# A change to a kernel

A Trainium2 kernel in Tile for eight cores. Each change is traced through the code before it is run; then its result is given, and at the end why.

## The inputs

From the reference program:

~~~python
D_MODEL = 1024
BATCH = 1
SEQ = 1024
DEPTH = 2
MEM_LEN = 256
EPS = 1e-6
Q_BLOCK = 128
A_HEADS = 8
A_QK_DIM = 64
A_V_DIM = 2 * A_QK_DIM
A_WIDTH = A_HEADS * A_V_DIM
B_WIDTH = D_MODEL // 2
CONV_W = 3
C_HEADS = 12
C_DIM = 128
C_WIDTH = C_HEADS * C_DIM
X_HEADS = 4
X_DIM = 128
X_WIDTH = X_HEADS * X_DIM
EVEN_MIX = A_WIDTH + B_WIDTH + X_WIDTH
ODD_MIX = C_WIDTH + X_WIDTH
EVEN_IN = 4 * A_WIDTH + 4 * B_WIDTH + 2 * X_WIDTH
ODD_IN = 4 * C_WIDTH + C_HEADS + 2 * X_WIDTH
kernel_name = "hybrid_diffattn_shortconv_fox_memxattn"
_drawn_inputs = setup_float32
def setup_float32(seed: int = 0) -> dict:
    key = jax.random.key(0)
    ks = jax.random.split(key, 32)
    it = iter(range(32))
    ne = (DEPTH + 1) // 2
    no = DEPTH // 2
    def nrm(shape, scale):
        return scale * jax.random.normal(ks[next(it)], shape, jnp.float32)
    def gain(shape):
        return 1.0 + 0.02 * jax.random.normal(ks[next(it)], shape, jnp.float32)
    return {
        "x": nrm((BATCH, SEQ, D_MODEL), 1.0),
        "mem": nrm((BATCH, MEM_LEN, D_MODEL), 1.0),
        "e_norm_g": gain((ne, D_MODEL)),
        "e_w_in": nrm((ne, D_MODEL, EVEN_IN), D_MODEL ** -0.5),
        "e_w_out": nrm((ne, EVEN_MIX, D_MODEL), EVEN_MIX ** -0.5),
        "e_a_q_norm_g": gain((ne, A_QK_DIM)),
        "e_a_k_norm_g": gain((ne, A_QK_DIM)),
        "e_a_lambda": nrm((ne, 4, A_QK_DIM), 0.1),
        "e_a_out_norm_g": gain((ne, A_V_DIM)),
        "e_b_conv_w": nrm((ne, CONV_W, B_WIDTH), CONV_W ** -0.5),
        "e_b_conv_b": nrm((ne, B_WIDTH), 0.02),
        "e_x_q_norm_g": gain((ne, X_DIM)),
        "e_x_k_norm_g": gain((ne, X_DIM)),
        "e_mem_norm_g": gain((ne, D_MODEL)),
        "e_w_mem_kv": nrm((ne, D_MODEL, 2 * X_WIDTH), D_MODEL ** -0.5),
        "o_norm_g": gain((no, D_MODEL)),
        "o_w_in": nrm((no, D_MODEL, ODD_IN), D_MODEL ** -0.5),
        "o_w_out": nrm((no, ODD_MIX, D_MODEL), ODD_MIX ** -0.5),
        "o_c_q_norm_g": gain((no, C_DIM)),
        "o_c_k_norm_g": gain((no, C_DIM)),
        "o_c_forget_b": 3.0 + nrm((no, C_HEADS), 0.5),
        "o_x_q_norm_g": gain((no, X_DIM)),
        "o_x_k_norm_g": gain((no, X_DIM)),
        "o_mem_norm_g": gain((no, D_MODEL)),
        "o_w_mem_kv": nrm((no, D_MODEL, 2 * X_WIDTH), D_MODEL ** -0.5),
    }
def setup_float32(seed=0):
    import zlib
    import numpy as np
    out = dict(_drawn_inputs(seed))
    spreads = {}
    factors = {'e_norm_g': 3.353,
     'e_a_q_norm_g': 8.0,
     'e_a_k_norm_g': 8.0,
     'e_a_out_norm_g': 8.0,
     'e_b_conv_b': 8.0,
     'e_x_q_norm_g': 8.0,
     'e_x_k_norm_g': 8.0,
     'e_mem_norm_g': 8.0,
     'o_norm_g': 8.0,
     'o_c_q_norm_g': 8.0,
     'o_c_k_norm_g': 8.0,
     'o_x_q_norm_g': 8.0,
     'o_x_k_norm_g': 8.0,
     'o_mem_norm_g': 8.0}
    for name, (base, spread) in spreads.items():
        noise = np.random.default_rng([zlib.crc32(name.encode()), seed]).standard_normal(out[name].shape)
        drawn = base * np.exp(spread * noise) if base else spread * noise
        out[name] = __import__('jax').numpy.asarray(drawn.astype(out[name].dtype))
    for name, factor in factors.items():
        out[name] = (out[name] * factor).astype(out[name].dtype)
    return out
def setup_inputs():
    return {k: jnp.asarray(v).astype(jnp.bfloat16) for k, v in setup_float32(0).items()}
~~~

## The kernel

This version passes the check below. Parts that the changes do not touch are left out, as marked.

~~~python
import contextlib
import math
import concourse.bass as bass
from concourse import mybir
F32 = mybir.dt.float32
F16 = mybir.dt.float16
BF16 = mybir.dt.bfloat16
ALU = mybir.AluOpType
ACT = mybir.ActivationFunctionType
AX = mybir.AxisListType
GROUPS = [list(range(8))]
EPS = 1e-6
# ... lines 13 to 20 left out
def run(tasks):
    tasks = sorted(tasks, key=lambda a: a[0])
# ... lines 23 to 27 left out
        for gen in active:
# ... lines 29 to 35 left out
def kernel(tc, ins, outs):
    nc = tc.nc
    out = outs[0]
    pid_s = nc.sync.partition_id()
# ... lines 40 to 42 left out
    par_s, pair_s = pid_s % 2, pid_s // 2
    par_p = pid_p % 2
    v, s, g, pe = nc.vector, nc.scalar, nc.gpsimd, nc.tensor
    x, mem = ins["x"], ins["mem"]
    with contextlib.ExitStack() as st:
        cp = st.enter_context(tc.sbuf_pool(name="cp", bufs=1))
        wp = st.enter_context(tc.sbuf_pool(name="wp", bufs=1))
        w2 = st.enter_context(tc.sbuf_pool(name="w2", bufs=2))
        w3 = st.enter_context(tc.sbuf_pool(name="w3", bufs=3))
        pS = st.enter_context(tc.psum_pool(name="pS", bufs=2))
        pP = st.enter_context(tc.psum_pool(name="pP", bufs=2))
        pT = st.enter_context(tc.psum_pool(name="pT", bufs=2))
# ... lines 55 to 58 left out
        def tps(dt=F16):
            return pT.tile([128, 1024 if dt != F32 else 512], dt, name="tps")
        def colload(dst, src, off, k0=0, k1=8):
            nc.sync.dma_start(out=dst, in_=src[128 * k0:128 * k1, bass.ds(off, 128)].rearrange("(k p) c -> p k c", p=128))
        xt, memt = [None] * 8, [None] * 2
        W0c = wp.tile([128, 8, 1024], F16, name="W0c", tag="W0c")
        W0 = W0c[:, :, 0:512]
        Wc = W0c[:, :, 512:1024].rearrange("p k (b c) -> p k b c", b=4)
        Wx = wp.tile([128, 8, 256], F16, name="Wx", tag="Wx")
        Wm = [wp.tile([128, 8, 256], F16, name="Wm0", tag="Wm"), None]
        WO0 = wp.tile([128, 16, 1024], BF16, name="WO0", tag="WO")
        xs = wp.tile([128, 1024], BF16, name="xs")
        W1 = wp.tile([128, 8, 768], BF16, name="W1")
        W1s = wp.tile([128, 8, 512], BF16, name="W1s")
        Wf = wp.tile([128, 8, 12], BF16, name="Wf")
        wi0, wi1 = ins["e_w_in"][0], ins["o_w_in"][0]
        def xtile(name):
            return wp.tile([128, 1024], BF16, name=name, tag="xt", bufs=4)
        def loadx(t):
            xt[t] = xtile(f"xt{t}")
            nc.sync.dma_start(out=xt[t][:], in_=x[0, 128 * t:128 * (t + 1), :])
        prow = cp.tile([64, 128], BF16, name="prow")
        prows = {}
        def row(name, src, r, n=1):
            prows[name] = r
            return lambda: nc.sync.dma_start(out=prow[r:r + n, 0:src.shape[-1]], in_=src)
        small = []
        for i_, (nm, key) in enumerate((("ge", "e_norm_g"), ("gme", "e_mem_norm_g"), ("gmo", "o_mem_norm_g"), ("go", "o_norm_g"))):
            small.append(row(nm, ins[key][0].rearrange("(k p) -> k p", p=128), 8 * i_, 8))
        aq = ins["e_a_q_norm_g"][0:1, :]
        ak = ins["e_a_k_norm_g"][0:1, :]
# ... lines 90 to 93 left out
        for i_, (nm, key) in enumerate((("exq", "e_x_q_norm_g"), ("exk", "e_x_k_norm_g"), ("ocq", "o_c_q_norm_g"),
                                        ("ock", "o_c_k_norm_g"), ("oxq", "o_x_q_norm_g"), ("oxk", "o_x_k_norm_g"))):
            small.append(row(nm, ins[key][0:1, :], 34 + i_))
        prows["cw"], prows["cb"] = 40, 43
        small.append(lambda: nc.sync.dma_start(out=prow[40:43, :], in_=ins["e_b_conv_w"][0][:, bass.ds(pair_s * 128, 128)]))
        small.append(lambda: nc.sync.dma_start(out=prow[43:44, :], in_=ins["e_b_conv_b"][0:1, bass.ds(pair_s * 128, 128)]))
# ... lines 100 to 102 left out
        small.append(lambda: nc.sync.dma_start(out=gout[:], in_=ins["e_a_out_norm_g"][0].partition_broadcast(128)))
        small.append(lambda: nc.sync.dma_start(out=lamr[:], in_=ins["e_a_lambda"][0].rearrange("a d -> (a d)").partition_broadcast(128)))
        small.append(lambda: nc.sync.dma_start(out=fb[:], in_=ins["o_c_forget_b"][0].partition_broadcast(128)))
        def some(n):
            for _ in range(n):
                if small:
                    small.pop(0)()
        v.memset(prow[:], 0.0)
        loadx(0)
        some(1)
        for b in range(4):
            colload(W0[:, :, 128 * b:128 * (b + 1)].bitcast(BF16), wi0, pid_s * 128 + 1024 * b)
            some(2)
        for t in (1, 2):
            loadx(t)
            some(3)
        for t in range(2):
            memt[t] = xtile(f"memt{t}")
            nc.sync.dma_start(out=memt[t][:], in_=mem[0, 128 * t:128 * (t + 1), :])
            some(3)
        for b in range(2):
            colload(Wm[0][:, :, 128 * b:128 * (b + 1)].bitcast(BF16), ins["e_w_mem_kv"][0], pair_s * 128 + 512 * b)
            loadx(3 + b)
        for b in range(2):
            colload(Wx[:, :, 128 * b:128 * (b + 1)].bitcast(BF16), wi0, pair_s * 128 + 6144 + 512 * b)
            some(2)
        loadx(5)
        for b in (1, 0, 2, 3):
            colload(Wc[:, :, b, :].bitcast(BF16), wi0, pair_s * 128 + 4096 + 512 * b)
            if b in (0, 2):
                loadx(6 if b == 0 else 7)
        some(99)
        for h in range(2):
            for e in range(2):
                nc.sync.dma_start(
                    out=xs[64 * h + 32 * e:64 * h + 32 * e + 32, :],
                    in_=x[0, bass.ds(512 * h + 128 * e + (pid_s // 4) * 256 + (pid_s % 4) * 32, 32), :])
        for a in range(4):
            nc.sync.dma_start(
                out=WO0[:, 4 * a:4 * a + 4, :],
                in_=ins["e_w_out"][0][512 * a:512 * a + 512, :].rearrange("(k p) c -> p k c", p=128))
        def gate(dst, src):
            g.tensor_copy(out=dst, in_=src)
        hA = pair_s * 384 + par_s * 256
        hB = pair_s * 384 + 128
        def load_W1(src):
            nc_off = [hA, hA + 1536, hB + 1536, hA + 3072, hB + 3072, hA + 4608]
            gate(Wf[0:1, 0, 0:1], src)
            nc.sync.dma_start(out=Wf[:], in_=wi1[:, 6144:6156].rearrange("(k p) c -> p k c", p=128))
            for i, off in enumerate(nc_off):
                gate(W1[0:1, 0, 128 * i:128 * i + 1], src)
                colload(W1[:, :, 128 * i:128 * (i + 1)], wi1, off)
        def load_W1s(src):
            for i, off in enumerate([hB, pair_s * 128 + 6156, hB + 4608, pair_s * 128 + 6668]):
                gate(W1s[0:1, 0, 128 * i:128 * i + 1], src)
                colload(W1s[:, :, 128 * i:128 * (i + 1)], wi1, off)
            Wm[1] = wp.tile([128, 8, 256], F16, name="Wm1", tag="Wm")
            for b in range(2):
                d = Wm[1][:, :, 128 * b:128 * (b + 1)].bitcast(BF16)
                gate(d[0:1, 0, 0:1], src)
                colload(d, ins["o_w_mem_kv"][0], pair_s * 128 + 512 * b)
        ones16 = cp.tile([128, 128], F16, name="ones16")
        g.memset(ones16[:], 1.0)
        id16 = cp.tile([128, 128], F16, name="id16")
        g.affine_select(out=id16[:], in_=ones16[:], compare_op=ALU.is_equal, fill=0.0, base=0,
                        pattern=[[-1, 128]], channel_multiplier=1)
        idb = cp.tile([128, 128], BF16, name="idb")
        g.tensor_copy(out=idb[:], in_=id16[:])
        nhalf = cp.tile([128, 8], F32, name="nhalf")
        g.memset(nhalf[:], -0.5)
        def rstd(dst, src, n):
            w_ = dst.shape[1]
# ... lines 175 to 183 stand in the diff
            s.activation(out=jk[0:p], in_=src, func=ACT.Square, accum_out=ss[0:p])
            rstd(ss[0:p], ss[0:p], 1024)
            yield None
            un = w2.tile([128, 1024], F16, name="un")
            v.tensor_scalar(out=un[0:p], in0=src, scalar1=ss[0:p], scalar2=None, op0=ALU.mult)
            yield un
        v.memset(uT[0][:, :, 0:2], 0.0)
        zb = cp.tile([128, 256], BF16, name="zb")
        g.memset(zb[:], 0.0)
        cmask = cp.tile([128, 128], BF16, name="cmask")
        g.affine_select(out=cmask[:], in_=zb[:, 0:128], compare_op=ALU.is_ge, fill=NEG, base=0,
                        pattern=[[-1, 128]], channel_multiplier=1)
        sl8 = cp.tile([128, 8], F32, name="sl8")
        for h in range(8):
# ... lines 198 to 212 stand in the diff
        ge, gme, gmo, go = (pcol[:, 8 * i_:8 * i_ + 8] for i_ in range(4))
        def pcols(a, b):
            tp = tps(BF16)
            pe.transpose(tp[:, 0:64], prow[:], idb[0:64, 0:64])
            v.tensor_copy(out=pcol[:, a:b], in_=tp[:, a:b])
        def prod(name, a, b, c):
            t_ = cp.tile([128, 1], F32, name=name)
            v.tensor_scalar(out=t_[:], in0=pcol[:, prows[a]:prows[a] + 1], scalar1=pcol[:, prows[b]:prows[b] + 1], scalar2=c,
                            op0=ALU.mult, op1=ALU.mult)
            return t_
        def params():
            P["gA0"] = prod("gA0", "aqg", "akg", 0.125)
        def params1():
            goutf = cp.tile([128, 128], F32, name="goutf")
            v.tensor_scalar(out=goutf[:], in0=gout[:], scalar1=(1.0 - lam_init) * 0.5, scalar2=None, op0=ALU.mult)
            P["goutf"] = goutf
            lp = cp.tile([128, 2, 64], F32, name="lp")
            lam4 = lamr[:].rearrange("p (a d) -> p a d", a=4)
            v.tensor_tensor(out=lp[:], in0=lam4[:, 0:4:2, :], in1=lam4[:, 1:4:2, :], op=ALU.mult)
            ls = cp.tile([128, 2], F32, name="ls")
            v.tensor_reduce(out=ls[:], in_=lp[:], axis=AX.X, op=ALU.add)
            le = cp.tile([128, 2], F32, name="le")
            s.activation(out=le[:], in_=ls[:], func=ACT.Exp)
            nlam = cp.tile([128, 1], F32, name="nlam")
            v.tensor_tensor(out=nlam[:], in0=le[:, 1:2], in1=le[:, 0:1], op=ALU.subtract)
            v.tensor_scalar(out=nlam[:], in0=nlam[:], scalar1=-lam_init, scalar2=None, op0=ALU.add)
            P["nlam"] = nlam
        def params2():
# ... lines 241 to 245 left out
            P["xsT"] = xsT
        def resid():
            tp = tps(BF16)
            for k in range(8):
                pe.transpose(tp[:, 128 * k:128 * (k + 1)], xs[:, 128 * k:128 * (k + 1)], idb[:])
            v.tensor_copy(out=P["xsT"][:], in_=tp[:].rearrange("p (k q) -> p k q", k=8))
        def consts1():
            smask2 = cp.tile([128, 2, 256], BF16, name="smask2")
            for p_ in range(2):
                g.affine_select(out=smask2[:, p_, :], in_=zb[:], compare_op=ALU.is_ge, fill=NEG,
                                base=128 * p_, pattern=[[-1, 256]], channel_multiplier=1)
            smask = cp.tile([128, 256], BF16, name="smask")
            v.tensor_copy(out=smask[:], in_=smask2[:, bass.ds(par_v, 1), :].rearrange("p a b -> p (a b)"))
# ... lines 259 to 261 left out
            g.tensor_copy(out=idf[:], in_=id16[0:64, 0:64])
            P["onesb"], P["idf"] = onesb, idf
# ... lines 264 to 266 left out
            g.affine_select(out=tri[:], in_=onesf[:], compare_op=ALU.is_ge, fill=0.0, base=0,
                            pattern=[[1, 128]], channel_multiplier=-1)
            P["smask"], P["onesf"], P["tri"] = smask, onesf, tri
        def fold(W, gk, k, w):
            wk = W[:, k] if len(W.shape) == 3 else W[:, k].rearrange("p a b -> p (a b)")
            v.tensor_scalar(out=wk, in0=wk.bitcast(BF16), scalar1=gk[:, k:k + 1], scalar2=None, op0=ALU.mult)
        mT = wp.tile([128, 8, 256], F16, name="mT")
        mkT = [wp.tile([128, 256], F16, name=f"mkT{l}") for l in range(2)]
        mv = [wp.tile([128, 2, 128], F16, name=f"mv{l}") for l in range(2)]
        def mem_norm(t):
            gen = norm_tok(memt[t][:], 128, "m")
            next(gen)
            yield
            un = next(gen)
            yield
            tp = tps()
            for k in range(8):
                pe.transpose(tp[:, 128 * k:128 * (k + 1)], un[:, 128 * k:128 * (k + 1)], id16[:])
            s.copy(out=mT[:, :, 128 * t:128 * (t + 1)], in_=tp[:].rearrange("p (k q) -> p k q", k=8))
        def mem_kv(l):
            for k in range(8):
# ... lines 288 to 295 left out
            s.activation(out=mv[l][:], in_=pr[:, :, 128:256], func=ACT.Copy, scale=0.5)
            ksq = w2.tile([128, 2, 128], F32, name="ksq", tag="qsq", bufs=1)
            s.activation(out=ksq[:], in_=pr[:, :, 0:128], func=ACT.Square)
            kss = w3.tile([128, 2], F32, name="kss")
            v.tensor_reduce(out=kss[:], in_=ksq[:], axis=AX.X, op=ALU.add)
            rstd(kss[:], kss[:], 128)
            yield
            kn = w2.tile([128, 2, 128], F16, name="kn")
            v.tensor_tensor(out=kn[:], in0=pr[:, :, 0:128], in1=bc(kss[:], 2, 128), op=ALU.mult)
            yield
            tp = tps()
# ... lines 307 to 315 stand in the diff
        def exp_rows(ps, n, nm, name, w):
            Pt = w2.tile([128, w], F16, name="P" + name)
            l = w3.tile([128, 1], F32, name="l" + name)
            s.activation(out=Pt[:, 0:n], in_=ps, func=ACT.Exp, bias=nm[:], accum_out=l[:])
            rl = w3.tile([128, 1], F32, name="rl" + name)
            v.reciprocal(out=rl[:], in_=l[:])
            return Pt, rl
# ... lines 323 to 328 stand in the diff
            s.activation(out=qsq[:], in_=src, func=ACT.Square)
            qss = w3.tile([128, a], F32, name="qss" + name)
            v.tensor_reduce(out=qss[:], in_=qsq[:], axis=AX.X, op=ALU.add)
            rstd(qss[:], qss[:], d)
            return qss
        def pv_finish(Pt, rl, nblk, vfn, gz, dst, on_act):
            tp = tps()
            for kb in range(nblk):
                pe.transpose(tp[:, 128 * kb:128 * (kb + 1)], Pt[:, 128 * kb:128 * (kb + 1)], id16[:])
            PT = w2.tile([128, 1024], F16, name="PT", bufs=2)
            if on_act:
                s.copy(out=PT[:, 0:128 * nblk], in_=tp[:, 0:128 * nblk])
            else:
                v.tensor_copy(out=PT[:, 0:128 * nblk], in_=tp[:, 0:128 * nblk])
            yield
            o = tps(F32)
            for kb in range(nblk):
                pe.matmul(o[:, 0:128], lhsT=PT[:, 128 * kb:128 * (kb + 1)], rhs=vfn(kb), start=(kb == 0), stop=(kb == nblk - 1))
            y = w3.tile([128, 128], F16, name="y")
            v.scalar_tensor_tensor(out=y[:], in0=o[:, 0:128], scalar=rl[:], in1=gz, op0=ALU.mult, op1=ALU.mult)
            yield
            y_out(y, dst)
        def y_out(y, dst):
            tp2 = tps()
            pe.transpose(tp2[:, 0:128], y[:], id16[:])
            v.tensor_copy(out=dst, in_=tp2[:, 0:128].rearrange("p (c r) -> p c r", c=4))
        ys = [[wp.tile([128, 8, 128], F16, name=f"ys{l}{h}", tag=f"ys{h}") for h in range(2)] for l in range(2)]
        h1 = [wp.tile([128, 8, 64], F32, name=f"h1{h}") for h in range(2)]
        def xattn(l, i, qT, gz):
            ps = prj()
            pe.matmul(ps[:, 0:256], lhsT=qT, rhs=mkT[l][:], start=True, stop=True)
            nm = rowmax(ps[:, 0:256], "x")
            Pt, rl = exp_rows(ps[:, 0:256], 256, nm, "x", 256)
            yield
            a = i % 2
            yield from pv_finish(Pt, rl, 2, lambda kb: mv[l][:, kb, :], gz, ys[l][i // 2][:, 4 * a:4 * a + 4, 64:96], True)
        def tile0(t):
            h, c0 = t // 4, 2 + 128 * (t % 4)
            gen = norm_tok(xt[t][:], 128, "t")
            next(gen)
            yield
            un = next(gen)
            yield
            tp = tps()
            for k in range(8):
                pe.transpose(tp[:, 128 * k:128 * (k + 1)], un[:, 128 * k:128 * (k + 1)], id16[:])
            v.tensor_copy(out=uT[h][:, :, c0:c0 + 128], in_=tp[:].rearrange("p (k q) -> p k q", k=8))
            if t == 3:
                v.tensor_copy(out=uT[1][:, :, 0:2], in_=uT[0][:, :, 512:514])
            yield
            if t == 0:
                pcols(0, 8)
                for k in range(8):
                    fold(W0, ge, k, 512)
                pcols(8, 64)
                params()
            ps = prj()
            for k in range(8):
# ... lines 387 to 396 stand in the diff
            qn = w2.tile([128, 4, 64], F16, name="qn")
            v.tensor_tensor(out=qn[:], in0=qk, in1=bc(qss[:], 2, 64), op=ALU.mult)
            yield
            tp = tps()
            qf = qn[:].rearrange("p a d -> p (a d)")
# ... lines 402 to 411 stand in the diff
            for j in range(2):
# ... lines 413 to 429 stand in the diff
            for q0 in range(0, t + 1, 4):
                q1 = min(t + 1, q0 + 4)
                ap = tps(F32)
                for kb in range(q0, q1):
                    for j in range(2):
                        pe.matmul(ap[:, 128 * (kb - q0):128 * (kb - q0 + 1)], lhsT=Ps[j][0][:, 128 * kb:128 * (kb + 1)], rhs=D[j][:],
                                  start=(j == 0), stop=(j == 1))
                if q0 == 0:
                    s.copy(out=AT[:, 128 * q0:128 * q1], in_=ap[:, 0:128 * (q1 - q0)])
                else:
                    v.tensor_copy(out=AT[:, 128 * q0:128 * q1], in_=ap[:, 0:128 * (q1 - q0)])
# ... lines 441 to 454 stand in the diff
        def x0(i):
            h, a = i // 2, i % 2
            if i == 0:
                params2()
                for k in range(8):
                    fold(Wx, ge, k, 256)
                yield
# ... lines 462 to 475 stand in the diff
            xqT = w2.tile([128, 128], F16, name="xqT")
            s.activation(out=xqT[:], in_=tp[:, 0:128], func=ACT.Copy, scale=P["gX0"][:])
            yield
            yield from xattn(0, i, xqT[:], z[:])
        def conv(h):
            if h == 0:
                for k in range(8):
                    fold(Wc, ge, k, 512)
                yield
            pss = {}
            def proj(b, off, n):
                ps = prj()
                for a in range(2):
                    for k in range(8):
                        pe.matmul(ps[:, n * a:n * a + n], lhsT=Wc[:, k, b, :],
                                  rhs=uT[h][:, k, bass.ds(par_p * 128 + (256 * a + off), n)], start=(k == 0), stop=(k == 7))
                return ps[:, 0:2 * n].rearrange("p (a q) -> p a q", a=2)
            pc = proj(1, 0, 130)
            bcs = w2.tile([128, 2, 130], F32, name="bcs", bufs=1)
            s.copy(out=bcs[:], in_=pc)
            yield
            ph = proj(0, 0, 130)
            tt = w2.tile([128, 2, 130], F32, name="tt", bufs=1)
            v.tensor_tensor(out=tt[:], in0=ph, in1=bcs[:], op=ALU.mult)
            yield
            cwf, cbf = P["cwf"], P["cbf"]
            c0 = w2.tile([128, 2, 128], F32, name="c0", bufs=1)
            v.tensor_scalar(out=c0[:], in0=tt[:, :, 2:130], scalar1=cwf[:, 2:3], scalar2=cbf[:], op0=ALU.mult, op1=ALU.add)
# ... lines 504 to 512 left out
        def a2a(src, dst):
            with tc.collective(replica_groups=GROUPS, shared_outs=[dst], sems=1) as cc:
                (recv,) = cc.sems
                inc = cc.remote_dma_broadcast_einops(dst, src, remote_sem=recv, rearrange="R p S f -> S p R f")
                cc.wait_inc(recv, inc, acquire=[dst])
        def allg(src, dst, pat):
            with tc.collective(replica_groups=GROUPS, shared_outs=[dst], sems=1) as cc:
                (recv,) = cc.sems
                inc = cc.remote_dma_broadcast_einops(dst, src, remote_sem=recv, repeat=pat)
# ... lines 522 to 543 left out
        def exch0(h):
            ps = None
            for ps in outproj(0, h, WO0):
                if ps is None:
                    yield
            if h == 0:
                load_W1(P["rY"][0:1, 0, 0:1])
            hT = h1[h]
            p3 = ps[:].rearrange("p (k q) -> p k q", k=8)
            v.tensor_tensor(out=hT[:], in0=p3, in1=P["xsT"][:, :, 64 * h:64 * h + 64], op=ALU.add)
            sq = w2.tile([128, 8, 64], BF16, name="hsq", tag="hsq", bufs=1)
            s.activation(out=sq[:], in_=hT[:], func=ACT.Square)
            hg = w2.tile([128, 8, 64], F32, name="hg", tag="hg", bufs=1)
            v.tensor_tensor(out=hg[:], in0=hT[:], in1=bc(go, 2, 64), op=ALU.mult)
            yield
            pm = prj()
            for k in range(8):
                pe.matmul(pm[0:64, 0:1], lhsT=sq[:, k, :], rhs=P["onesb"][:, 0:1], start=(k == 0), stop=(k == 7))
            rs = w2.tile([64, 1], F32, name="rs")
            v.tensor_scalar(out=rs[:], in0=pm[0:64, 0:1], scalar1=1.0 / 1024, scalar2=EPS, op0=ALU.mult, op1=ALU.add)
            g.tensor_tensor(out=rs[:], in0=rs[:], in1=nhalf[0:64, 0:1], op=ALU.pow)
            yield
            rb = prj()
            pe.matmul(rb[:, 0:64], lhsT=rs[:].broadcast_to([64, 128]), rhs=P["idf"][:], start=True, stop=True)
            uS = w2.tile([128, 8, 64], F16, name="uS", bufs=1)
            v.tensor_tensor(out=uS[:], in0=hg[:], in1=bc(rb[:, 0:64], 1, 8), op=ALU.mult)
            uR[h] = wp.tile([128, 8, 8, 64], F16, name=f"uR{h}", tag="uR")
            allg(uS[:], uR[h][:], "R p k f -> S p R k f")
# ... lines 572 to 579 stand in the diff
            if h == 0:
                load_W1s(uR[0][0:1, 0, 0, 0:1])
                Wf2 = cp.tile([128, 8, 2], F16, name="Wf2")
                fb2 = cp.tile([128, 2], F32, name="fb2")
                for j, c in ((0, pair_v * 3 + par_v * 2), (1, pair_v * 3 + 1)):
                    v.tensor_copy(out=Wf2[:, :, j], in_=Wf[:, :, bass.ds(c, 1)].rearrange("p k o -> p (k o)"))
                    v.tensor_copy(out=fb2[:, j:j + 1], in_=fb[:, bass.ds(c, 1)])
                P["Wf2"], P["fb2"] = Wf2, fb2
                v.memset(pre[:, 0, :], 0.0)
            else:
                WO1[0] = wp.tile([128, 16, 1024], BF16, name="WO1", tag="WO")
                for a in range(4):
                    gate(WO1[0][0:1, 4 * a, 0:1], uR[1][0:1, 0, 0, 0:1])
                    nc.sync.dma_start(
                        out=WO1[0][:, 4 * a:4 * a + 4, :],
                        in_=ins["o_w_out"][0][512 * a:512 * a + 512, :].rearrange("(k p) c -> p k c", p=128))
            u1[h] = wp.tile([128, 8, 514], F16, name=f"u1{h}", tag=f"uT{h}")
            for t in range(4):
                a, e = t // 2, t % 2
                src = uR[h][:, 4 * a:4 * a + 4, :, 32 * e:32 * e + 32].rearrange("p c k r -> p k c r")
                dst = u1[h][:, :, 128 * t:128 * t + 128].rearrange("p k (c r) -> p k c r", c=4)
                v.tensor_copy(out=dst, in_=src)
            yield
            pf = tps(F32)
            for t in range(4):
                for k in range(8):
                    pe.matmul(pf[:, 2 * t:2 * t + 2], lhsT=u1[h][:, k, 128 * t:128 * t + 128], rhs=P["Wf2"][:, k, :], start=(k == 0), stop=(k == 7))
            fx = w2.tile([128, 4, 2], F32, name="fx")
# ... lines 608 to 615 left out
            for t in range(4 * h, min(7, 4 * h + 4)):
                v.tensor_tensor(out=pre[:, t + 1, :], in0=pre[:, t, :], in1=lf[:, t, :], op=ALU.add)
            yield
            pc = tps(F32)
            pe.matmul(pc[:, 0:8], lhsT=P["tri"][:], rhs=lf[:, 4 * h:4 * h + 4, :].rearrange("p a b -> p (a b)"), start=True, stop=False)
            pe.matmul(pc[:, 0:8], lhsT=P["onesf"][:], rhs=pre[:, 4 * h:4 * h + 4, :].rearrange("p a b -> p (a b)"), start=False, stop=True)
            cum = w2.tile([128, 8], F32, name="cum")
            v.tensor_scalar(out=cum[:], in0=pc[:, 0:8], scalar1=-1.0, scalar2=None, op0=ALU.mult)
            spl = w2.tile([128, 3, 8], BF16, name="spl")
# ... lines 625 to 629 left out
            for j in range(2):
# ... lines 631 to 634 left out
                                  rhs=idb[:], start=(i == 0), stop=(i == 2))
                s.copy(out=Bc[j][:, 512 * h:512 * h + 512], in_=pb[:])
            yield
        def fox(l, qT, j, nblk, mask, mlo, vfn, gz, dst):
            n = 128 * nblk
            S = big()
            for c in range(0, n, 512):
# ... lines 642 to 652 stand in the diff
        def tile1(t):
            h, c0 = t // 4, 128 * (t % 4)
            ps, ps2 = prj(), prj()
            for k in range(8):
# ... lines 657 to 667 stand in the diff
            yield
            tp = tps()
            for b in range(3):
                pe.transpose(tp[:, 128 * b:128 * (b + 1)], qn[:, b, :], id16[:])
            qT = w2.tile([128, 128], F16, name="qT1")
            s.activation(out=qT[:], in_=tp[:, 0:128], func=ACT.Copy, scale=P["gC1"][:])
# ... lines 674 to 689 stand in the diff
            yield
            tp = tps()
            for b in range(2):
                pe.transpose(tp[:, 128 * b:128 * (b + 1)], qn[:, b, :], id16[:])
            qT = w2.tile([128, 2, 128], F16, name="qT2")
# ... lines 695 to 701 stand in the diff
            while live:
                for q in list(live):
                    try:
                        next(q)
                    except StopIteration:
                        live.remove(q)
                if live:
                    yield
        def exch1(h):
# ... lines 711 to 714 left out
            h2T = w2.tile([128, 8, 64], BF16, name="h2T", tag="hsq", bufs=1)
            v.tensor_tensor(out=h2T[:], in0=ps[:].rearrange("p (k q) -> p k q", k=8), in1=h1[h][:], op=ALU.add)
            yield
            tp = tps(BF16)
            for k in range(8):
                pe.transpose(tp[0:64, 128 * k:128 * k + 128], h2T[:, k, :], idb[:])
            h2 = w2.tile([64, 1024], BF16, name="h2", tag="un")
            s.copy(out=h2[:, 0:512], in_=tp[0:64, 0:512])
            v.tensor_copy(out=h2[:, 512:1024], in_=tp[0:64, 512:1024])
            yield
            fin = wp.tile([64, 8, 1024], BF16, name=f"fin{h}", tag="W0c")
            allg(h2[:], fin[:], "R p f -> S p R f")
            yield
            for a in range(2):
                for e in range(2):
                    r0 = 512 * h + 256 * a + 128 * e
                    (nc.sync if e else nc.scalar).dma_start(
                        out=out[0, r0:r0 + 128, :].rearrange("(c r) d -> r c d", c=4),
                        in_=fin[32 * e:32 * e + 32, 4 * a:4 * a + 4, :])
        def once(fn, *a):
            fn(*a)
            yield
        tasks = [(2 * t, tile0(t)) for t in range(4)] + [(9 + 2 * t, tile0(4 + t)) for t in range(4)]
        tasks += [(1, mem_norm(0)), (2, mem_norm(1)), (4, mem_kv(0)), (3, once(consts1)), (9, once(resid))]
        tasks += [(6, x0(0)), (10, x0(1)), (8, conv(0)), (15, x0(2)), (19, x0(3)), (17, conv(1))]
        tasks += [(17, exch0(0)), (26, exch0(1))]
        T1 = 26
        tasks += [(T1, gates(0)), (T1 + 1, mem_kv(1))]
        tasks += [(T1 + 1 + 2 * t, tile1(t)) for t in range(4)]
        tasks += [(T1 + 5, b1(0)), (T1 + 9, b1(1))]
        T2 = T1 + 9
        tasks += [(T2, gates(1))]
        tasks += [(T2 + 1 + 2 * t, tile1(4 + t)) for t in range(4)]
        tasks += [(T2 + 5, b1(2)), (T2 + 9, b1(3))]
        tasks += [(T2 + 8, exch1(0)), (T2 + 18, exch1(1))]
        run(tasks)
~~~

## The check

Each version is built for the chip and then run in the instruction-level simulator with its race detector on. The run must end, and the outputs must be finite and agree with the reference within bounds. A version can fail by a data race, a semaphore race, a deadlock, NaN or inf, wrong values, a read of memory that it has not written, or a refusal by the build. The simulator fills memory that was never written with NaN and refuses most reads of bytes that still belong to an earlier tile. Tile gives a tile its slot at its first write; tiles of one tag take their slots in the order in which the code first writes them, while other ready work may be reordered; a deadlock over slots is found when the kernel is built.

## Change 1, to the kernel above

~~~diff
--- before.py
+++ after.py
@@ -175,9 +175,9 @@
             g.tensor_scalar(out=dst, in0=src, scalar1=1.0 / n, scalar2=EPS, op0=ALU.mult, op1=ALU.add)
             g.tensor_tensor(out=dst, in0=dst, in1=nhalf[:, 0:w_] if dst.shape[0] == 128 else nhalf[0:dst.shape[0], 0:w_], op=ALU.pow)
         uT = [wp.tile([128, 8, 514], F16, name=f"uT{h}", tag=f"uT{h}") for h in range(2)]
-        K0 = [wp.tile([128, 1024], F16, name=f"K0{j}", tag=("Ka", "Kb")[j]) for j in range(2)]
+        K0 = wp.tile([128, 1024], F16, name="K0")
+        QKVZ = [wp.tile([128, 512], F16, name=f"qkvz{t}") for t in range(8)]
         Q0 = [[wp.tile([128, 128], F16, name=f"Q0{j}_{b}") for b in range(3)] for j in range(2)]
-        V0 = wp.tile([128, 8, 128], F16, name="V0", tag="V0")
         def norm_tok(src, p, name):
             jk = w2.tile([128, 1024], BF16, name="sqj", tag="junk", bufs=1)
             ss = w3.tile([128, 1], F32, name="ss")
@@ -198,15 +198,13 @@
             v.memset(sl8[:, h:h + 1], 2.0 ** (-(h + 1)))
         slope = cp.tile([128, 1], F32, name="slope")
         v.tensor_copy(out=slope[:], in_=sl8[:, bass.ds(pid_v, 1)])
-        kio = wp.tile([128, 1024], F32, name="kio", tag="kio")
-        g.iota(kio[:], pattern=[[1, 1024]], base=0, channel_multiplier=0, allow_small_or_imprecise_dtypes=True)
+        AL = wp.tile([128, 1024], F32, name="AL", tag="AL")
+        g.iota(AL[:], pattern=[[1, 1024]], base=0, channel_multiplier=0, allow_small_or_imprecise_dtypes=True)
+        v.tensor_scalar(out=AL[:], in0=AL[:], scalar1=slope[:], scalar2=None, op0=ALU.mult)
         for j in range(2):
             z0 = 64 * (1 - j)
-            v.memset(K0[j][z0:z0 + 64, :], 0.0)
             for b in range(3):
                 v.memset(Q0[j][b][z0:z0 + 64, :], 0.0)
-                v.memset(Q0[j][b][z0:z0 + 1, :], 1.0)
-            v.tensor_scalar(out=K0[j][z0:z0 + 1, :], in0=kio[z0:z0 + 1, :], scalar1=slope[z0:z0 + 1, :], scalar2=None, op0=ALU.mult)
         lam_init = 0.8 - 0.6 * math.exp(-0.3 * 0)
         P = {}
         pcol = cp.tile([128, 64], F32, name="pcol")
@@ -307,9 +305,9 @@
             for t in range(2):
                 pe.transpose(tp[:, 128 * t:128 * (t + 1)], kn[:, t, :], id16[:])
             v.tensor_copy(out=mkT[l][:], in_=tp[:, 0:256])
-        def silu2(src, n, name, bufs=2):
+        def silu2(src, n, name, bufs=2, scale=0.5):
             th = w2.tile([128, n], F32, name="th" + name, bufs=bufs)
-            s.activation(out=th[:], in_=src, func=ACT.Tanh, scale=0.5)
+            s.activation(out=th[:], in_=src, func=ACT.Tanh, scale=scale)
             z = w3.tile([128, n], F32, name="z" + name, bufs=1 if name == "c" else 3 if name in "dx" else 2)
             v.scalar_tensor_tensor(out=z[:], in0=th[:], scalar=1.0, in1=src, op0=ALU.add, op1=ALU.mult)
             return z
@@ -323,6 +321,12 @@
         def rowmax(ps, name):
             nm = w3.tile([128, 1], F32, name="nm" + name)
             v.tensor_reduce(out=nm[:], in_=ps, axis=AX.X, op=ALU.max, negate=True)
+            return nm
+        def biasmax(ps, bias, name):
+            m = w3.tile([128, 1], F32, name="m" + name)
+            v.tensor_tensor_reduce(out=ps, in0=ps, in1=bias, scale=1.0, scalar=-3.0e38, op0=ALU.add, op1=ALU.max, accum_out=m[:])
+            nm = w3.tile([128, 1], F32, name="nm" + name)
+            v.tensor_scalar(out=nm[:], in0=m[:], scalar1=-1.0, scalar2=None, op0=ALU.mult)
             return nm
         def head_norm(src, a, d, name):
             qsq = w2.tile([128, a, d], F32, name="qsq" + name, tag="qsq", bufs=1)
@@ -387,10 +391,11 @@
                 pe.matmul(ps[:], lhsT=uT[h][:, k, c0:c0 + 128], rhs=W0[:, k, :], start=(k == 0), stop=(k == 7))
             if t == 0:
                 params1()
-            s.copy(out=V0[:, t, :], in_=ps[:, 256:384])
-            qk = ps[:, 0:256].rearrange("p (a d) -> p a d", a=4)
+            A = QKVZ[t]
+            s.copy(out=A[:], in_=ps[:])
+            qk = A[:, 0:256].rearrange("p (a d) -> p a d", a=4)
             qss = head_norm(qk, 4, 64, "d")
-            z = silu2(ps[:, 384:512], 128, "d")
+            z = silu2(A[:, 384:512], 128, "d")
             gz = w3.tile([128, 128], F32, name="gzd", bufs=4)
             g.tensor_tensor(out=gz[:], in0=z[:], in1=P["goutf"][:], op=ALU.mult)
             yield
@@ -402,10 +407,10 @@
             for b in range(2):
                 pe.transpose(tp[:, 128 * b:128 * (b + 1)], qf[:, 128 * b:128 * (b + 1)], id16[:])
             Qs = [Q0[j][t % 3] for j in range(2)]
+            v.tensor_copy(out=K0[:, 128 * t:128 * (t + 1)], in_=tp[:, 128:256])
             for j in range(2):
                 r0 = 64 * j
-                s.activation(out=Qs[j][r0:r0 + 64, :], in_=tp[r0:r0 + 64, 0:128], func=ACT.Copy, scale=P["gA0"][r0:r0 + 64, :])
-                v.tensor_copy(out=K0[j][r0:r0 + 64, 128 * t:128 * (t + 1)], in_=tp[r0:r0 + 64, 128:256])
+                v.tensor_scalar(out=Qs[j][r0:r0 + 64, :], in0=tp[r0:r0 + 64, 0:128], scalar1=P["gA0"][r0:r0 + 64, :], scalar2=None, op0=ALU.mult)
             yield
             n = 128 * (t + 1)
             Ps = []
@@ -413,17 +418,15 @@
                 S = big()
                 for c in range(0, n, 512):
                     c1 = min(n, c + 512)
-                    pe.matmul(S[:, c:c1], lhsT=Qs[j][:], rhs=K0[j][:, c:c1], start=True, stop=c1 != n)
+                    pe.matmul(S[:, c:c1], lhsT=Qs[j][:], rhs=K0[:, c:c1], start=True, stop=c1 != n)
                 pe.matmul(S[:, 128 * t:n], lhsT=idb[:], rhs=cmask[:], start=False, stop=True)
-                nm = rowmax(S[:, 0:n], f"d{j}")
+                nm = biasmax(S[:, 0:n], AL[:, 0:n], f"d{j}")
                 Ps.append(exp_rows(S[:, 0:n], n, nm, f"d{j}", 1024))
             D = []
             for j in range(2):
                 d = w3.tile([128, 128], F16, name=f"diag{j}")
-                if j == 0:
-                    g.tensor_scalar(out=d[:], in0=id16[:], scalar1=Ps[j][1][:], scalar2=None, op0=ALU.mult)
-                else:
-                    g.tensor_scalar(out=d[:], in0=id16[:], scalar1=Ps[j][1][:], scalar2=P["nlam"][:], op0=ALU.mult, op1=ALU.mult)
+                v.tensor_scalar(out=d[:], in0=id16[:], scalar1=Ps[j][1][:], scalar2=P["nlam"][:] if j else None,
+                                op0=ALU.mult, **(dict(op1=ALU.mult) if j else {}))
                 D.append(d)
             yield
             AT = w2.tile([128, 1024], F16, name="PT", bufs=2)
@@ -441,14 +444,16 @@
             yield
             o = prj()
             for kb in range(t + 1):
-                pe.matmul(o[:, 0:128], lhsT=AT[:, 128 * kb:128 * (kb + 1)], rhs=V0[:, kb, :], start=(kb == 0), stop=(kb == t))
+                pe.matmul(o[:, 0:128], lhsT=AT[:, 128 * kb:128 * (kb + 1)], rhs=QKVZ[kb][:, 256:384], start=(kb == 0), stop=(kb == t))
             jk = w2.tile([128, 1024], BF16, name="osq", tag="junk", bufs=1)
             oss = w3.tile([128, 1], F32, name="oss")
             s.activation(out=jk[:, 0:128], in_=o[:, 0:128], func=ACT.Square, accum_out=oss[:])
+            og = w3.tile([128, 128], F32, name="og", bufs=2)
+            v.tensor_tensor(out=og[:], in0=o[:, 0:128], in1=gz[:], op=ALU.mult)
             rstd(oss[:], oss[:], 128)
             yield
             y = w3.tile([128, 128], F16, name="y")
-            v.scalar_tensor_tensor(out=y[:], in0=o[:, 0:128], scalar=oss[:], in1=gz[:], op0=ALU.mult, op1=ALU.mult)
+            v.tensor_scalar(out=y[:], in0=og[:], scalar1=oss[:], scalar2=None, op0=ALU.mult)
             yield
             a, e = (t % 4) // 2, t % 2
             y_out(y, ys[0][h][:, 4 * a:4 * a + 4, 32 * e:32 * e + 32])
@@ -462,14 +467,16 @@
             ps = prj()
             for k in range(8):
                 pe.matmul(ps[:, 0:256], lhsT=uT[h][:, k, bass.ds(par_p * 128 + (256 * a + 2), 128)], rhs=Wx[:, k, :], start=(k == 0), stop=(k == 7))
+            A = w2.tile([128, 256], F16, name="xqz")
+            s.copy(out=A[:], in_=ps[:, 0:256])
             jk = w2.tile([128, 1024], BF16, name="xsq", tag="junk", bufs=1)
             qss = w3.tile([128, 1], F32, name="xss")
-            s.activation(out=jk[:, 0:128], in_=ps[:, 0:128], func=ACT.Square, accum_out=qss[:])
+            s.activation(out=jk[:, 0:128], in_=A[:, 0:128], func=ACT.Square, accum_out=qss[:])
             rstd(qss[:], qss[:], 128)
-            z = silu2(ps[:, 128:256], 128, "x")
+            z = silu2(A[:, 128:256], 128, "x")
             yield
             qn = w2.tile([128, 128], F16, name="xn")
-            v.tensor_scalar(out=qn[:], in0=ps[:, 0:128], scalar1=qss[:], scalar2=None, op0=ALU.mult)
+            v.tensor_scalar(out=qn[:], in0=A[:, 0:128], scalar1=qss[:], scalar2=None, op0=ALU.mult)
             yield
             tp = tps()
             pe.transpose(tp[:, 0:128], qn[:], id16[:])
@@ -572,8 +579,9 @@
             yield
         WO1 = [None]
         K1 = wp.tile([128, 2, 1024], F16, name="K1", tag="Wx")
-        V1 = [wp.tile([128, 8, 128], F16, name=f"V1{j}", tag=("V0", "Ka")[j]) for j in range(2)]
-        Bc = [wp.tile([128, 1024], F32, name=f"Bc{j}", tag=("kio", "Bc1")[j]) for j in range(2)]
+        QKV1 = [None] * 8
+        VZ1 = [wp.tile([128, 256], F16, name=f"vz{t}") for t in range(8)]
+        Bc = [wp.tile([128, 1024], F32, name=f"Bc{j}", tag=("AL", "Bc1")[j]) for j in range(2)]
         lf = wp.tile([128, 8, 2], F32, name="lf")
         pre = wp.tile([128, 8, 2], F32, name="pre")
         def gates(h):
@@ -642,11 +650,7 @@
                 c1 = min(n, c + 512)
                 pe.matmul(S[:, c:c1], lhsT=qT, rhs=K1[:, j, c:c1], start=True, stop=not (mlo < c1))
             pe.matmul(S[:, mlo:n], lhsT=idb[:], rhs=mask, start=False, stop=True)
-            m = w3.tile([128, 1], F32, name=f"mf{j}")
-            v.tensor_tensor_reduce(out=S[:, 0:n], in0=S[:, 0:n], in1=Bc[j][:, 0:n], scale=1.0, scalar=-3.0e38,
-                                   op0=ALU.add, op1=ALU.max, accum_out=m[:])
-            nm = w3.tile([128, 1], F32, name=f"nmf{j}")
-            v.tensor_scalar(out=nm[:], in0=m[:], scalar1=-1.0, scalar2=None, op0=ALU.mult)
+            nm = biasmax(S[:, 0:n], Bc[j][:, 0:n], f"d{j}")
             Pt, rl = exp_rows(S[:, 0:n], n, nm, f"d{j}", 1024)
             yield
             yield from pv_finish(Pt, rl, nblk, vfn, gz, dst, j == 1)
@@ -657,11 +661,12 @@
                 pe.matmul(ps[:], lhsT=u1[h][:, k, c0:c0 + 128], rhs=W1[:, k, 0:512], start=(k == 0), stop=(k == 7))
             for k in range(8):
                 pe.matmul(ps2[:, 0:256], lhsT=u1[h][:, k, c0:c0 + 128], rhs=W1[:, k, 512:768], start=(k == 0), stop=(k == 7))
-            qk = ps[:, 0:384].rearrange("p (a d) -> p a d", a=3)
+            A = QKV1[t] = wp.tile([128, 512], F16, name=f"qkv1{t}", tag=f"qkvz{t}")
+            s.copy(out=A[:], in_=ps[:])
+            s.activation(out=VZ1[t][:], in_=ps2[:, 0:256], func=ACT.Copy, scale=0.5)
+            qk = A[:, 0:384].rearrange("p (a d) -> p a d", a=3)
             qss = head_norm(qk, 3, 128, "1")
-            s.activation(out=V1[0][:, t, :], in_=ps[:, 384:512], func=ACT.Copy, scale=0.5)
-            s.activation(out=V1[1][:, t, :], in_=ps2[:, 0:128], func=ACT.Copy, scale=0.5)
-            gz = silu2(ps2[:, 128:256], 128, "d")
+            gz = silu2(VZ1[t][:, 128:256], 128, "d", scale=1.0)
             yield
             qn = w2.tile([128, 3, 128], F16, name="qn1")
             v.tensor_tensor(out=qn[:], in0=qk, in1=bc(qss[:], 2, 128), op=ALU.mult)
@@ -674,16 +679,18 @@
             v.tensor_copy(out=K1[:, :, 128 * t:128 * (t + 1)], in_=tp[:, 128:384].rearrange("p (j q) -> p j q", j=2))
             yield
             a, e = (t % 4) // 2, t % 2
-            yield from fox(1, qT[:], 0, t + 1, cmask[:], 128 * t, lambda kb: V1[0][:, kb, :], gz[:],
+            yield from fox(1, qT[:], 0, t + 1, cmask[:], 128 * t, lambda kb: QKV1[kb][:, 384:512], gz[:],
                            ys[1][h][:, 4 * a:4 * a + 4, 32 * e:32 * e + 32])
         def b1(i):
             h, a = i // 2, i % 2
             ps = prj()
             for k in range(8):
                 pe.matmul(ps[:], lhsT=u1[h][:, k, bass.ds(par_p * 128 + 256 * a, 128)], rhs=W1s[:, k, :], start=(k == 0), stop=(k == 7))
-            qk = ps[:, 0:256].rearrange("p (a d) -> p a d", a=2)
+            A = w2.tile([128, 512], F16, name="bqz")
+            s.copy(out=A[:], in_=ps[:])
+            qk = A[:, 0:256].rearrange("p (a d) -> p a d", a=2)
             qss = head_norm(qk, 2, 128, "2")
-            gz = silu2(ps[:, 256:512], 256, "b", bufs=1)
+            gz = silu2(A[:, 256:512], 256, "b", bufs=1)
             yield
             qn = w2.tile([128, 2, 128], F16, name="qn2")
             v.tensor_tensor(out=qn[:], in0=qk, in1=bc(qss[:], 2, 128), op=ALU.mult)
@@ -695,7 +702,7 @@
             s.activation(out=qT[:, 0, :], in_=tp[:, 0:128], func=ACT.Copy, scale=P["gC1"][:])
             s.activation(out=qT[:, 1, :], in_=tp[:, 128:256], func=ACT.Copy, scale=P["gX1"][:])
             yield
-            gb = fox(1, qT[:, 0, :], 1, 2 * i + 2, P["smask"][:], 256 * i, lambda kb: V1[1][:, kb, :], gz[:, 0:128],
+            gb = fox(1, qT[:, 0, :], 1, 2 * i + 2, P["smask"][:], 256 * i, lambda kb: VZ1[kb][:, 0:128], gz[:, 0:128],
                      ys[1][h][:, 4 * a:4 * a + 4, 96:128])
             gx = xattn(1, i, qT[:, 1, :], gz[:, 128:256])
             live = [gb, gx]
~~~

### Trace

1. The hunks, in order.
   - Setup: the pair `K0` (tags Ka, Kb) becomes one `K0`; eight `QKVZ` tiles appear; `V0` goes.
   - `kio` becomes `AL`, scaled by `slope`; the ones row of `Q0` and the bias row of `K0` go.
   - `silu2` takes `scale`; `biasmax` is new (tags md0/md1, nmd0/nmd1).
   - tile0: PSUM `ps` is copied to `QKVZ[t]`; `K0` is written whole; the Q scale moves to VectorE; bias is added by `biasmax`; the diagonals move to VectorE; V is read from `QKVZ`; `og` is new (2 bufs).
   - x0: `xqz` is new.
   - Layer 1: `V1` is replaced by `QKV1` (tags qkvz0..7) and `VZ1`; `Bc[0]` takes tag AL.
   - fox uses `biasmax`; tile1 and b1 read SBUF copies; `bqz` is new.

2. Does one `K0` mix the two halves? `Q0[j]` is zeroed on rows `z0:z0 + 64`, and tile0 writes only `Qs[j][r0:r0 + 64, :]` with r0 = 64j. For j=0, rows 64..127 of Q stay 0, so K rows 64..127 contribute 0. The matmul reads `K0[:, c:c1]` up to n = 128(t+1): 128 columns at t=0, 640 at t=4, 1024 at t=7. Each block is written by `v.tensor_copy(out=K0[:, 128 * t:128 * (t + 1)]` before that trip's scores. The zero-fill of `K0` is therefore not needed.

3. Is the removed bias restored? The old term was 1 · slope · k in row z0. The new `AL` is iota times `slope`, written on all partitions before any task runs, and `op0=ALU.add` adds it. The mask matmul still precedes `biasmax`. The in-place `AL` scale has identical input and output patterns, not a partial overlap. The exponent then reads the biased S, because `out=ps`. Values agree.

4. `biasmax` operands: in0 and out are PSUM F32, in1 is SBUF F32. The Trainium skill's PSUM page allows one PSUM tensor input to VectorE and asks for 4-byte writes; both hold. Its maximum m is negated into nm before `bias=nm[:]`. fox had the same instruction with S up to 1024 columns, and its new tag md{j} has the same [128, 1] shape. This closes.

5. Other new VectorE operands. The Q scaling takes tp from PSUM and gA0 from SBUF at the same start row, 0 or 64. The diagonal has two F32 [128, 1] scalars for j=1, and no op1 for j=0. `og` reads one PSUM and one SBUF tensor. No instruction has two SBUF tensors starting in different quadrants. gz is written before `og` reads it.

6. Scale factors in layer 1. `VZ1` holds 0.5·[vB, zA]. With `scale=1.0`, tanh receives zA/2, and (th+1)·zA/2 is silu(zA), half the old gz. Head A now reads V unscaled from `QKV1[kb][:, 384:512]`, where it used to be halved, so the product is equal. Head B reads `VZ1[kb][:, 0:128]` at half scale against 2·silu from b1: equal. W1's column order q, kA, kB, vA, vB, zA matches these slices. F16 copies of projections of order 3 to 8 do not overflow.

7. Slot order for the reused tags. tile0(7) starts at 15; its o matmul comes after eight yields, tick 23, and its `AL` read comes after six, tick 21. gates(0) starts at 26 and tile1(0) at 27. The last accesses of `QKVZ[0]` and `AL` are thus coded before the first write of `QKV1[0]` and `Bc[0]`, and do not depend on them. `xqz`, `bqz` and `og` are read at most one yield after their write, with two slots each. No cycle is found.

8. Space. The names of the bufs=1 `Q0` tiles act as separate tags, so `QKVZ` and `VZ1` are additive. Growth: `K0` 2048 + `QKVZ` 8·1024 + `VZ1` 8·512 + `xqz` 1024 + `bqz` 2048 + `og` 1024 = 18432. Removed: Ka, Kb 4096 and V0 2048; the small fox tags save 192 net. Net is +12096 bytes per partition. The total has to be formed.

9. Pool wp after the change, in bytes:
   - W0c 16384, Wx 4096, Wm 4096, WO 32768: 57344.
   - xs 2048, W1 12288, W1s 8192, Wf 192: 80064.
   - xt 8192, uT 16448: 104704.
   - K0 2048, QKVZ 8192, Q0 1536: 116480.
   - AL and Bc1 8192, mT 4096, mkT and mv 2048: 130816.
   - ys 4096, h1 4096, uR 8192: 147200.
   - VZ1 4096, lf and pre 128: 151424.

10. Pool w2:
   - junk 2048, un 4096, qsq 1536, kn 1024: 8704.
   - Pd0 and Pd1 8192, Px 1024: 17920.
   - thd, thx, thb 3072: 20992.
   - PT 4096, qn 1024, xn and xqT 1024: 27136.
   - bcs, tt, c0 3136: 30272.
   - hsq, hg, uS, rs 4160: 34432.
   - qn1 1536, qT1 512, qn2 and qT2 2048: 38528.
   - fx, cum, spl 256: 38784.
   - xqz 1024, bqz 2048: 41856.
   
   w3: zd, zx 3072, zb 2048, gzd 2048, diagonals 1536, y 768, og 1024, plus about 18 scalars of 96 bytes: 12224. The conv z adds up to 1024 if conv calls `silu2` in left-out lines.

11. cp, from printed tiles and from loads whose shapes fix them (gout, lamr): about 7100. Sum: 151424 + 41856 + 12224 + 7100 = 212604 bytes. The left-out declarations must be added: `xsT` receives [128, 8, 128] from a BF16 transpose, at least 2048; the exchange buffer `rY`, about 2048 or more; conv's remaining tiles. The total is at least about 216600.

12. The Trainium skill's SBUF page gives 224 KiB active and about 208 KiB usable after the descriptor scratch: 212992 bytes. The new total passes that by some 3.6 KiB or more. Cross-check with the passing version: 216600 − 12096 is about 204500, which fits with about 8 KiB to spare, so the sum does not contradict it. The growth of 12096 exceeds that spare. If the scratch were not reserved (229376), the change would fit; no printed line settles this.

13. Weighing. Steps 2 to 7 find values, operands and slot order sound; the riskiest reuse, `QKV1[t]` over `QKVZ[t]`, closes by the task times in step 7. The remaining fault is space: eight `QKVZ` tiles and eight untagged `VZ1` tiles replace 6 KiB that layers used to share. It would be met at build, before any run. The forecast is a refusal for lack of SBUF, with doubt over the exact limit and the left-out tiles.

Verdict before the run: the build refuses it (chance of passing: 40 in 100).

### Result

The version was refused by the build.

~~~text
ValueError: Not enough space for pool "w3" with 12.9375 kb per partition, max_allocated=0 in MemoryType.SB. There was 5.03125 kb per partition left
Pool allocated at kernel.py:51
~~~

## Trying a fix

Steps 8 to 12 found this. "w3" needs 12.9375 kb and 5.03125 kb is left: 7.90625 kb, or 8096 bytes, short. The change's 12096 bytes of growth exceed the spare. A repair must overlay at least 8096 bytes on buffers alive at other times.

~~~diff
--- before.py
+++ after.py
@@ -68,7 +68,7 @@
         Wm = [wp.tile([128, 8, 256], F16, name="Wm0", tag="Wm"), None]
         WO0 = wp.tile([128, 16, 1024], BF16, name="WO0", tag="WO")
-        xs = wp.tile([128, 1024], BF16, name="xs")
+        xs = wp.tile([128, 1024], BF16, name="xs", tag="W1s")
         W1 = wp.tile([128, 8, 768], BF16, name="W1")
-        W1s = wp.tile([128, 8, 512], BF16, name="W1s")
+        W1s = wp.tile([128, 8, 512], BF16, name="W1s", tag="W1s")
         Wf = wp.tile([128, 8, 12], BF16, name="Wf")
         wi0, wi1 = ins["e_w_in"][0], ins["o_w_in"][0]
@@ -176,5 +176,5 @@
             g.tensor_tensor(out=dst, in0=dst, in1=nhalf[:, 0:w_] if dst.shape[0] == 128 else nhalf[0:dst.shape[0], 0:w_], op=ALU.pow)
         uT = [wp.tile([128, 8, 514], F16, name=f"uT{h}", tag=f"uT{h}") for h in range(2)]
-        K0 = wp.tile([128, 1024], F16, name="K0")
+        K0 = wp.tile([128, 1024], F16, name="K0", tag="Bc1")
         QKVZ = [wp.tile([128, 512], F16, name=f"qkvz{t}") for t in range(8)]
         Q0 = [[wp.tile([128, 128], F16, name=f"Q0{j}_{b}") for b in range(3)] for j in range(2)]
@@ -468,5 +468,5 @@
             for k in range(8):
                 pe.matmul(ps[:, 0:256], lhsT=uT[h][:, k, bass.ds(par_p * 128 + (256 * a + 2), 128)], rhs=Wx[:, k, :], start=(k == 0), stop=(k == 7))
-            A = w2.tile([128, 256], F16, name="xqz")
+            A = w2.tile([128, 256], F16, name="xqz", tag="bqz")
             s.copy(out=A[:], in_=ps[:, 0:256])
             jk = w2.tile([128, 1024], BF16, name="xsq", tag="junk", bufs=1)
@@ -581,5 +581,5 @@
         K1 = wp.tile([128, 2, 1024], F16, name="K1", tag="Wx")
         QKV1 = [None] * 8
-        VZ1 = [wp.tile([128, 256], F16, name=f"vz{t}") for t in range(8)]
+        VZ1 = [wp.tile([128, 4, 256], F16, name=f"vz{t}", tag="xt", bufs=4) for t in range(2)]
         Bc = [wp.tile([128, 1024], F32, name=f"Bc{j}", tag=("AL", "Bc1")[j]) for j in range(2)]
         lf = wp.tile([128, 8, 2], F32, name="lf")
@@ -664,8 +664,8 @@
             A = QKV1[t] = wp.tile([128, 512], F16, name=f"qkv1{t}", tag=f"qkvz{t}")
             s.copy(out=A[:], in_=ps[:])
-            s.activation(out=VZ1[t][:], in_=ps2[:, 0:256], func=ACT.Copy, scale=0.5)
+            s.activation(out=VZ1[h][:, t % 4, :], in_=ps2[:, 0:256], func=ACT.Copy, scale=0.5)
             qk = A[:, 0:384].rearrange("p (a d) -> p a d", a=3)
             qss = head_norm(qk, 3, 128, "1")
-            gz = silu2(VZ1[t][:, 128:256], 128, "d", scale=1.0)
+            gz = silu2(VZ1[h][:, t % 4, 128:256], 128, "d", scale=1.0)
             yield
             qn = w2.tile([128, 3, 128], F16, name="qn1")
@@ -687,5 +687,5 @@
             for k in range(8):
                 pe.matmul(ps[:], lhsT=u1[h][:, k, bass.ds(par_p * 128 + 256 * a, 128)], rhs=W1s[:, k, :], start=(k == 0), stop=(k == 7))
-            A = w2.tile([128, 512], F16, name="bqz")
+            A = w2.tile([128, 512], F16, name="bqz", tag="bqz")
             s.copy(out=A[:], in_=ps[:])
             qk = A[:, 0:256].rearrange("p (a d) -> p a d", a=2)
@@ -703,5 +703,5 @@
             s.activation(out=qT[:, 1, :], in_=tp[:, 128:256], func=ACT.Copy, scale=P["gX1"][:])
             yield
-            gb = fox(1, qT[:, 0, :], 1, 2 * i + 2, P["smask"][:], 256 * i, lambda kb: VZ1[kb][:, 0:128], gz[:, 0:128],
+            gb = fox(1, qT[:, 0, :], 1, 2 * i + 2, P["smask"][:], 256 * i, lambda kb: VZ1[kb // 4][:, kb % 4, 0:128], gz[:, 0:128],
                      ys[1][h][:, 4 * a:4 * a + 4, 96:128])
             gx = xattn(1, i, qT[:, 1, :], gz[:, 128:256])
~~~

VZ1 in dead xt slots saves 4096 bytes, K0 under Bc1 2048, xs under W1s 2048 and the xqz/bqz tag 1024: 9216 against 8096, so 1120 remain. Each layer 1 tile is first written after the last printed read of its predecessor, so no slot cycle is expected. The risks are a left-out use of xs and a value or race fault that the refusal hid; steps 2 to 7 found neither. Chance of passing: 84 in 100.

The patched version passed the check.

The run confirms that the patched version builds and that its values and order hold in the simulator; it was not run on a chip. The patch cures the fault by sharing slots. It gives up separate storage: first writes of `VZ1`, `Bc[1]` and `W1s` now wait for the last reads of the x or mem tiles, `K0` and `xs`. "A repair must overlay" is too strong: fewer slots or smaller tiles also save bytes. No run tested a hunk alone.

## Why change 1 failed

The deciding rule is the one in the build's message: a pool must fit, at its full size, in the space left per partition. Without `offset=`, tiles with separate tags in a bufs=1 pool each keep their own space, whether or not they are in use at the same time. Before the change, `V1` took the tags V0 and Ka of layer 0 tiles and the projections were read from PSUM, which kept the total within the limit.

On a chip. The build refuses this version, so no program exists and nothing reaches a chip.

The trace in hindsight. The forecast was right, by the right cause. Steps 8 to 12 decided it: growth of about 12 KiB set against the room left.

Step 12's excess, "some 3.6 KiB or more", is a lower bound, well under the true shortfall. It is also misconverted: 216600 − 212992 is 3608 bytes, or 3.52 KiB. Step 13's "6 KiB that layers used to share" is too much: of the removed slots the printed layer 1 tiles took only V0 and Ka, 4096 bytes. Step 12's "about 8 KiB to spare" is false: 12096 − 8096 leaves about 4000 bytes. Step 10's `w3` sum of 12224, plus up to 1024 for the conv z, gives 13248, which is exactly the size in the message.

Step 11 rested on left-out lines (`rY`, conv's tiles), and step 12 left the limit open. The result settles that the total does not fit; it does not print the limit. Steps 2 to 7 on values and slot order were not run for the refused version. The pass of the patched version bears out their verdict on values and operands; its slots differ for `K0`, `xs`, `VZ1` and `xqz`.

To carry over. When a change adds tiles or gives them tags of their own, add up the net bytes per partition over all SBUF pools, counting each tag as its largest tile times its slots, and compare with the room left, before tracing values.
